# A change to a kernel

A Trainium2 kernel in Tile. Each change is traced through the code before it is run; then its result is given, and at the end why.

## The inputs

From the reference program:

~~~python
D_MODEL = 1024
BATCH = 1
SEQ = 512
DEPTH = 1
CHUNK = 64
N_META = 16
Q_BLOCK = 128
HEAD_DIM = 64
ROPE_DIM = HEAD_DIM // 4
ROPE_THETA = 500000.0
SB_HEADS = 8
DSA_HEADS = 8
KV_LATENT = 128
NOPE_DIM = HEAD_DIM - ROPE_DIM
IDX_HEADS = 8
IDX_DIM = 64
TOPK_MAX = 256
N_GROUPS = 4
EXP_PER_GROUP = 8
N_EXPERTS = N_GROUPS * EXP_PER_GROUP
TOP_E = 2
D_EXPERT = 512
EXPERT_BLOCK = 128
NORM_EPS = 1e-6
SB_W = SB_HEADS * HEAD_DIM
DSA_W = DSA_HEADS * HEAD_DIM
SPLITS = (SB_W, SB_W, SB_W, DSA_W, KV_LATENT, ROPE_DIM, IDX_HEADS * IDX_DIM, IDX_DIM, IDX_HEADS, D_MODEL, D_MODEL)
IN_WIDTH = 3 * SB_W + DSA_W + KV_LATENT + ROPE_DIM + IDX_HEADS * IDX_DIM + IDX_DIM + IDX_HEADS + 2 * D_MODEL
kernel_name = "hybrid_sb_dsa_hmoe_meta"
_drawn_inputs = setup_inputs
def setup_inputs(seed: int = 0) -> dict:
    key = jax.random.key(seed)
    ks = jax.random.split(key, 20)
    f32 = jnp.float32
    nrm = lambda k, shape, s: jax.random.normal(k, shape, f32) * s
    return {
        "x": nrm(ks[0], (BATCH, SEQ, D_MODEL), 1.0),
        "meta_tokens": nrm(ks[1], (N_META, D_MODEL), 1.0),
        "norm_mix_g": 1.0 + nrm(ks[2], (DEPTH, D_MODEL), 0.02),
        "w_in": nrm(ks[3], (DEPTH, D_MODEL, IN_WIDTH), D_MODEL ** -0.5),
        "w_uk": nrm(ks[4], (DEPTH, DSA_HEADS, KV_LATENT, NOPE_DIM), KV_LATENT ** -0.5),
        "w_uv": nrm(ks[5], (DEPTH, DSA_HEADS, KV_LATENT, HEAD_DIM), KV_LATENT ** -0.5),
        "w_up_a": nrm(ks[6], (DEPTH, SB_W, D_MODEL), SB_W ** -0.5),
        "w_up_b": nrm(ks[7], (DEPTH, DSA_W, D_MODEL), DSA_W ** -0.5),
        "w_o": nrm(ks[8], (DEPTH, D_MODEL, D_MODEL), D_MODEL ** -0.5),
        "norm_ffn_g": 1.0 + nrm(ks[9], (DEPTH, D_MODEL), 0.02),
        "w_group": nrm(ks[10], (DEPTH, D_MODEL, N_GROUPS), D_MODEL ** -0.5),
        "b_group": nrm(ks[11], (DEPTH, N_GROUPS), 0.01),
        "w_router": nrm(ks[12], (DEPTH, D_MODEL, N_EXPERTS), D_MODEL ** -0.5),
        "b_router": nrm(ks[13], (DEPTH, N_EXPERTS), 0.01),
        "w1": nrm(ks[14], (DEPTH, N_EXPERTS, D_MODEL, D_EXPERT), D_MODEL ** -0.5),
        "w3": nrm(ks[15], (DEPTH, N_EXPERTS, D_MODEL, D_EXPERT), D_MODEL ** -0.5),
        "w2": nrm(ks[16], (DEPTH, N_EXPERTS, D_EXPERT, D_MODEL), D_EXPERT ** -0.5),
        "norm_final_g": 1.0 + nrm(ks[17], (D_MODEL,), 0.02),
    }
def setup_inputs(seed=0):
    import zlib
    import numpy as np
    out = dict(_drawn_inputs(seed))
    spreads = {}
    factors = {'b_group': 3.206, 'b_router': 3.251, 'norm_final_g': 2.873}
    for name, (base, spread) in spreads.items():
        noise = np.random.default_rng([zlib.crc32(name.encode()), seed]).standard_normal(out[name].shape)
        drawn = base * np.exp(spread * noise) if base else spread * noise
        out[name] = __import__('jax').numpy.asarray(drawn.astype(out[name].dtype))
    for name, factor in factors.items():
        out[name] = (out[name] * factor).astype(out[name].dtype)
    return out
~~~

## The kernel

This version passes the check below. Parts that the changes do not touch are left out, as marked.

~~~python
from contextlib import ExitStack
import numpy as np
import concourse.bass as bass
import concourse.tile as tile
from concourse import mybir
from concourse._compat import with_exitstack
F32 = mybir.dt.float32
F32R = mybir.dt.float32r
F16 = mybir.dt.float16
BF16 = mybir.dt.bfloat16
I32 = mybir.dt.int32
U32 = mybir.dt.uint32
AF = mybir.ActivationFunctionType
ALU = mybir.AluOpType
AX = mybir.AxisListType
D = 1024
T = 512
NM = 16
NK = T + NM
NB = 4
NHEAD = 8
HD = 64
NE = 32
DE = 512
EPS = 1e-6
NEG = -1e30
SLOT = 4224
CAP = 64
MAX_OV = 16
O_QA, O_KA, O_VA, O_QB, O_CKV, O_QI, O_KI, O_GA, O_GB = 0, 512, 1024, 1536, 2048, 2192, 2704, 2776, 3800
C_ID, C_I128, C_COS, C_SIN, C_TOK, C_THR, C_TOKB, C_ONCE = 0, 128, 256, 296, 336, 344, 352, 360
C_MASK, C_ROPE, C_N = 360, 488, 616
# ... lines 33 to 54 left out
def halves(n):
    return [(0, n)] if n <= 512 else [(0, n // 2), (n // 2, n)]
GATES_A = [4, 4, 4, 4]
TOPK = [(3,), (2,), (1, 0), ()]
FAR = NE // 2 - 1
LEAD = 5
class Body:
    def __init__(self, ctx, tc, aps):
# ... lines 63 to 65 left out
        self.cp = ent(tc.tile_pool(name="cp", bufs=1))
        self.big = ent(tc.tile_pool(name="big", bufs=1))
        self.sm = ent(tc.tile_pool(name="sm", bufs=2))
        self.ps = ent(tc.tile_pool(name="ps", bufs=1, space=bass.MemoryType.PSUM))
        self.dr = ent(tc.tile_pool(name="dr", bufs=1, space=bass.MemoryType.DRAM))
        self.n = 0
        self.loads = []
        self.issued = []
        self.taken = 0
        self.how = []
        self.pre = []
        self.la = 0
        self.ahead = 4
        self.low = None
    def nm(self, s):
        self.n += 1
        return f"{s}{self.n}"
    def R(self, shape, dt=F32, s="r"):
        return self.big.tile(shape, dt, name=self.nm(s), tag="R", bufs=self.NR)
    def W(self, shape, dt=F32R, s="w"):
        return self.big.tile(shape, dt, name=self.nm(s), tag="W", bufs=self.NW)
    def P(self, shape, dt=F32, s="p"):
        return self.big.tile(shape, dt, name=self.nm(s), tag="P", bufs=self.NP)
    def A(self, shape, dt=F32, s="a"):
        return self.big.tile(shape, dt, name=self.nm(s), tag="A", bufs=self.NA)
    def H(self, shape, dt=F32, s="h"):
        return self.big.tile(shape, dt, name=self.nm(s), tag="H", bufs=self.NH)
    NR, NW, NP, NA, NH = 24, 11, 5, 4, 8
    def mm(self):
        return self.ps.tile([128, 512], F32, name=self.nm("mm"), tag="mm", bufs=5)
    def tr(self):
        return self.ps.tile([128, 512], F32, name=self.nm("tr"), tag="tr", bufs=2)
    def av(self):
        return self.ps.tile([128, 512], F32, name=self.nm("av"), tag="av", bufs=1)
    def S(self, shape, dt=F32, s="s", bufs=2, tag=None):
        return self.sm.tile(shape, dt, name=self.nm(s), tag=tag or s, bufs=bufs)
    def C(self, shape, dt=F32, s="c"):
        return self.cp.tile(shape, dt, name=self.nm(s), tag=self.nm(s), bufs=1)
    def queue(self, shape, *pieces, how=None, tile=None):
        self.loads.append((shape, pieces, tile or self.R))
        self.how.append(how or {})
    def run_ahead(self, n=None):
        want = min(len(self.loads), self.taken + (self.ahead if n is None else n))
        while len(self.issued) < want:
            shape, pieces, tile = self.loads[len(self.issued)]
            t = tile(shape, F32, "raw")
            for dst, src in pieces:
                self.nc.sync.dma_start(dst(t), src)
            self.issued.append(t)
    def take(self):
        self.run_ahead(max(self.ahead, 1))
        t = self.issued[self.taken]
        self.issued[self.taken] = None
        self.taken += 1
        self.run_ahead()
        return t
    def one(self):
        return self.pull(1)[0]
    def pull(self, k):
        while len(self.pre) < k + self.la and self.taken < len(self.loads):
            how = self.how[self.taken]
            raw = self.take()
            self.pre.append(raw if how == "raw" else self.split(raw, **how))
        r, self.pre = self.pre[:k], self.pre[k:]
        return r
    def lead(self, k=1):
        for _ in range(k):
            while self.taken < len(self.loads) and self.how[self.taken] == "raw":
                self.pre.append([self.take()])
            hi = None
            if self.taken < len(self.loads):
                raw = self.take()
                hi = self.W([128] + list(raw.shape[1:]))
                self.nc.scalar.activation(hi, raw, AF.Copy)
            self.lower()
            if hi is not None:
                self.low = raw, [hi]
                self.pre.append(self.low[1])
    def lower(self):
        if self.low:
            raw, parts = self.low
            lo = self.W([128] + list(raw.shape[1:]))
            self.nc.vector.tensor_tensor(lo, raw, parts[0].bitcast(F32), ALU.subtract)
            parts.append(lo)
            self.low = None
    def next(self):
        if not self.pre:
            self.lead()
        parts = self.pre.pop(0)
        if self.low and self.low[1] is parts:
            self.lower()
        return parts
    def split(self, raw, n=None, eng=None):
        nc = self.nc
        hi, lo = [self.W([128] + list(raw.shape[1:])) for _ in range(2)]
        r, h, l = (raw, hi, lo) if n is None else [t[:, :, :n] for t in (raw, hi, lo)]
        nc.scalar.activation(h, r, AF.Copy)
        (eng or nc.vector).tensor_tensor(l, r, h.bitcast(F32), ALU.subtract)
        return hi, lo
    def pair_split(self, hi, lo, src, scale=None):
        if scale is None:
            self.nc.scalar.activation(hi, src, AF.Copy)
            return self.nc.vector.tensor_tensor(lo, src, hi.bitcast(F32), ALU.subtract)
        else:
            self.nc.scalar.activation(hi, src, AF.Copy, scale=scale)
            self.nc.vector.scalar_tensor_tensor(lo, src, scale, hi.bitcast(F32), op0=ALU.mult, op1=ALU.subtract)
    def setup(self):
        nc, a = self.nc, self.a
# ... lines 174 to 177 left out
        self.idt = cs[:, C_ID:C_ID + 128]
        self.idb = self.C([128, 128], BF16, "idb")
        nc.vector.tensor_copy(self.idb, self.idt)
        once = self.H([128, C_N - C_ONCE], F32, "once")
        nc.scalar.dma_start(once, a["consts"][:, C_ONCE:C_N])
# ... lines 183 to 190 left out
        self.gat = [self.dr.tile([128, 8, 512], F32, name=f"gate{i}", tag=f"gate{i}") for i in range(2)]
        self.u2d = self.dr.tile([T, D], F32, name="u2d", tag="u2d")
        self.y2d = self.dr.tile([2 * T, D], F32, name="y2d", tag="y2d")
        win = a["w_in"].rearrange("(c p) n -> p c n", p=128)
        def unit(*cols, eng=None):
            for kh in range(2):
                pc, at = [], 0
                for c0, n in cols:
                    pc.append((lambda t, at=at, n=n: t[:, :, at:at + n],
                               win[:, 4 * kh:4 * kh + 4, c0:c0 + n]))
                    at += n
                self.queue([128, 4, 256], *pc, how=dict(n=at) if at < 256 else dict(eng=eng))
        def unit128(c0):
            self.queue([128, 8, 128], (lambda t: t, win[:, :, c0:c0 + 128]), how=dict(eng=nc.gpsimd) if c0 >= O_GA else None)
# ... lines 205 to 213 left out
        def gates(k):
            nonlocal n
            for i in range(n, n + k):
                unit128((O_GA if i < 8 else O_GB) + 128 * (i % 8))
            n += k
        def ups(w):
            v = a[w].rearrange("(c p) n -> p c n", p=128)
            for nh in range(2):
                for kp in range(2):
                    self.queue([128, 2, 512], (lambda t: t, v[:, 2 * kp:2 * kp + 2, 512 * nh:512 * nh + 512]))
                yield
# ... lines 225 to 243 left out
        self.expert_at = len(self.loads)
        pcs = [self.expert_pieces(a["w1"][e], a["w3"][e], a["w2"][e], i == NE - 1) for i, e in enumerate(self.experts())]
        order = []
        for e in range(NE):
            last = iter(pcs[e - 1][8:] if e > 0 else [])
            for g, (piece, c) in enumerate(zip(pcs[e][:8], self.spread(e))):
                order.append(piece)
                order += [next(last) for _ in range(c)]
        order += pcs[NE - 1][8:]
        for i, (shape, src, how) in enumerate(order):
            self.queue(shape, (lambda t: t, src), how=how, tile=self.P if 8 <= i < 8 + self.NP else None)
    def experts(self):
        return [i // 2 + 16 * (i % 2) for i in range(NE)]
    def spread(self, e):
        if e == 0:
            return [0] * 8
        return [0, 0, 1, 0, 1, 0, 1, 1] if e < NE - 1 else [0, 0, 0, 0, 0, 0, 0, 4]
    def expert_pieces(self, w1, w3, w2, cols=False):
        r = []
        for w in (w1, w3):
            v = w.rearrange("(p c) f -> p c f", p=128)
            for g in range(4):
                r.append(([128, 2, 512], v[:, 2 * g:2 * g + 2, :], None))
        v = w2.rearrange("(p c) f -> p c f", p=128)
        for g in range(4):
            if cols:
                n, c = divmod(g, 2)
                r.append(([128, 2, 512], v[:, 2 * c:2 * c + 2, 512 * n:512 * n + 512], "raw"))
            else:
                r.append(([128, 1, 1024], v[:, g:g + 1, :], "raw"))
        return r
    def rstd(self, x, rows=128):
        nc = self.nc
        junk = self.A([128, D], F32, "junk")
        ss = self.S([128, 1], F32, "ss")
        nc.scalar.activation(junk[:rows], x, AF.Square, accum_out=ss[:rows])
        ms = self.S([128, 1], F32, "ms")
        nc.vector.tensor_scalar(ms[:rows], ss[:rows], 1.0 / D, EPS, op0=ALU.mult, op1=ALU.add)
        rs = self.S([128, 1], F32, "rs")
        nc.gpsimd.tensor_tensor(rs[:rows], ms[:rows], self.nhalf[:rows], ALU.pow)
        return rs
    def warm(self):
        nc = self.nc
        z = self.H([128, 512], BF16, "zero")
        nc.vector.memset(z, 0.0)
        p = self.mm()
        for i in range(10):
            nc.tensor.matmul(p, z[:, 0:128], z, start=True, stop=True)
    def stage_u(self):
        nc, a = self.nc, self.a
# ... lines 294 to 302 left out
        for b in range(NB):
            t = self.R([128, D], F32, "x")
            nc.sync.dma_start(t, a["x"][128 * b:128 * b + 128])
            xs.append(t)
            self.run_ahead(1 if b < 2 else 0)
        self.run_ahead()
# ... lines 309 to 314 left out
        for b in range(NB + 1):
            x, rows = (xs[b], 128) if b < NB else (xm, NM)
            rs = self.rstd(x[:rows], rows)
            c0 = NM + 128 * b if b < NB else 0
            nc.vector.tensor_scalar(x[:rows], x[:rows], rs[:rows, 0:1], None, op0=ALU.mult)
            for q in range(2):
                p = self.tr()
# ... lines 322 to 334 left out
    def ust(self, c, b):
        if b < NB:
            cols = slice(NM + 128 * b, NM + 128 * b + 128)
            return self.uH[c // 2][:, c % 2, cols], self.uL[c // 2][:, c % 2, cols]
        return self.umH[:, c, :], self.umL[:, c, :]
    def proj_nat(self, blocks, n, evac):
        nc = self.nc
        w = self.pull(2)
        for i, b in enumerate(blocks):
            if i % 2 == 0:
                pt = self.mm()
            o = pt[:, 256 * (i % 2):256 * (i % 2) + n]
            for c in range(8):
                hi, lo = w[c // 4]
                sh, sl = self.ust(c, b)
                for k, (s, m) in enumerate(((sh, hi), (sh, lo), (sl, hi))):
                    nc.tensor.matmul(o, s, m[:, c % 4, :n], start=(c == 0 and k == 0), stop=(c == 7 and k == 2))
            evac(b, o)
    def proj_t(self, evac, keys=False):
        nc = self.nc
        hi, lo = self.pull(1)[0]
        for x0, x1 in [(0, 264), (264, 528)] if keys else [(NM, NK)]:
            p = self.mm()
            for c in range(8):
                uh, ul = self.uH[c // 2][:, c % 2, x0:x1], self.uL[c // 2][:, c % 2, x0:x1]
                for k, (s, m) in enumerate(((hi, uh), (hi, ul), (lo, uh))):
                    nc.tensor.matmul(p[:, :x1 - x0], s[:, c, :], m, start=(c == 0 and k == 0), stop=(c == 7 and k == 2))
            evac(x0, x1, p[:, :x1 - x0])
    def rope(self, o1, o2, x1, x2, cos, sin, shape):
# ... lines 364 to 376 left out
    def cossin(self, b0, nb):
        r = []
        for c in (C_COS, C_SIN):
            r.append(self.cs[:, c + 8 * b0:c + 8 * (b0 + nb)].rearrange("p (b f) -> p b f", b=nb))
        return r
    def stage_c(self):
# ... lines 383 to 386 left out
        def evac(b, p):
            nc.scalar.activation(cn[:, b, :] if b < NB else cm[:, 0, :], p, AF.Copy)
        self.proj_nat(list(range(5)), 216, evac)
        nc.vector.tensor_copy(self.wi, cn[:, :, 208:216])
        xt = self.P([128, 4, 2, 128], F32, "xt")
# ... lines 392 to 437 left out
    def q_pair_from_nat(self, t, g, scale):
        p = self.tr()
        for b in range(4):
            self.nc.tensor.transpose(p[:, 128 * b:128 * b + 128], t[b // 2][:, b % 2, 128 * g:128 * g + 128], self.idt)
        return self.q_pair(p, scale)
    def q_pair(self, p, scale):
        q = self.P([128, 2, 512], F32R, "Q")
        nc = self.nc
        for i, (s, d) in enumerate(((slice(0, 64), slice(64, 128)), (slice(64, 128), slice(0, 64)))):
            nc.scalar.activation(q[s, i], p[s], AF.Copy, scale=scale)
            nc.vector.scalar_tensor_tensor(q[d, i], p[s], scale, q[s, i].bitcast(F32), op0=ALU.mult, op1=ALU.subtract)
        return q
# ... lines 450 to 463 left out
    OFF = [0, 144, 416, 816]
    def stage_scores(self):
        nc = self.nc
        self.sc = self.cp.tile([128, 1344], F32, name="score", tag="score", bufs=1)
# ... lines 468 to 504 left out
    def v_tiles(self):
        v = [self.R([128, 8, 128], F32R, "V") for _ in range(4)]
        vm = self.R([128, 8, 128], F32R, "VM")
        self.nc.gpsimd.memset(vm.bitcast(F32), 0.0)
        return v, vm
    def v_put(self, v, vm, b, p, h0, nh):
        src = p.rearrange("p (h f) -> p h f", h=nh)
        if b < NB:
            self.pair_split(v[b][:, h0:h0 + nh, 0:64], v[b][:, h0:h0 + nh, 64:128], src)
        else:
            for par in range(2):
                rows = slice(64 * par, 64 * par + 64)
                t = vm[rows, h0:h0 + nh, :].rearrange("p (g r) f -> p g r f", r=2)[:, :, par, :]
                s = src[rows].rearrange("p (g r) f -> p g r f", r=2)[:, :, par, :]
                self.pair_split(t[:, :, 0:64], t[:, :, 64:128], s)
# ... lines 520 to 557 left out
    def gate_unit(self):
        u = self.gate_n
        self.gate_n += 1
        nc = self.nc
        def evac(x0, x1, p):
            s = self.H([128, 512], F32, "gst")
            nc.scalar.activation(s, p, AF.Copy)
            nc.scalar.dma_start(self.gat[u // 8][:, u % 8, :], s)
        self.proj_t(evac)
    def a_values(self):
        v, vm = self.v_tiles()
        for u in range(2):
            self.proj_nat(list(range(5)), 256, lambda b, p: self.v_put(v, vm, b, p, 4 * u, 4))
        self.va = v, vm
        self.ya = []
# ... lines 573 to 577 left out
        def evk(x0, x1, p):
            for i in range(2):
                s = slice(64 * i, 64 * i + 64)
                for d in (s, slice(64 - 64 * i, 128 - 64 * i)):
                    nc.scalar.activation(hl[i][d, 0, x0:x1], p[s], AF.Copy)
                for d in (s, slice(64 - 64 * i, 128 - 64 * i)):
                    nc.vector.tensor_tensor(hl[i][d, 1, x0:x1], p[s], hl[i][s, 0, x0:x1].bitcast(F32), ALU.subtract)
        self.proj_t(evk, keys=True)
        return qs[0], hl
    WID = [NM + 128 * (j + 1) for j in range(4)]
    PLACE = {3: (0, 0), 2: (1, 0), 1: (2, 0), 0: (2, 544)}
    LEN = [1056, 800, 832]
    def view(self, t, j):
        k, o = self.PLACE[j]
        return t[k][:, o:o + 2 * self.WID[j]].rearrange("p (i n) -> p i n", i=2)
# ... lines 593 to 639 left out
    def b_keys(self):
        nc, a = self.nc, self.a
        uk = self.A([128, 8, 128], F32, "uk")
        nc.gpsimd.memset(uk, 0.0)
        for r in range(2):
            nc.scalar.dma_start(uk[:, :, 64 * r + 16:64 * r + 64], a["w_uk"].rearrange("h c n -> c h n"))
        self.uk = self.R([128, 8, 128], F32R, "ukH"), self.R([128, 8, 128], F32R, "ukL")
        self.pair_split(self.uk[0], self.uk[1], uk)
# ... lines 648 to 684 left out
    def gate_load(self, br):
        gt = []
        for q in range(4):
            t = self.R([128, 2, 512], F32, "gate")
            self.nc.scalar.dma_start(t, self.gat[br][:, 2 * q:2 * q + 2, :])
            gt.append(t)
        for t in gt:
            self.nc.scalar.activation(t, t, AF.Tanh, scale=0.5)
        return gt
    def up_half(self, br, nh):
        nc = self.nc
        if br == 1 and nh == 0:
            self.zH, self.zL = [], []
        y = self.yb if br else self.ya
        w = self.pull(2)
        for d in range(4):
            dd = 4 * nh + d
            p = self.mm()
            for c in range(4):
                hi, lo = w[c // 2]
                wh, wl = hi[:, c % 2, 128 * d:128 * d + 128], lo[:, c % 2, 128 * d:128 * d + 128]
                for k, (s, m) in enumerate(((wh, 0), (wh, 1), (wl, 0))):
                    nc.tensor.matmul(p, s, y[c][:, m, :], start=(c == 0 and k == 0), stop=(c == 3 and k == 2))
            g = self.gt[br][dd // 2][:, dd % 2, :]
            nc.vector.scalar_tensor_tensor(g, g, 1.0, p, op0=ALU.add, op1=ALU.mult)
            if br == 1:
                o = self.gt[0][dd // 2][:, dd % 2, :]
                nc.gpsimd.tensor_tensor(o, o, g, ALU.add)
                if dd % 2 == 0:
                    self.zH.append(self.R([128, 2, 512], F32R, "zH"))
                    self.zL.append(self.R([128, 2, 512], F32R, "zL"))
                self.pair_split(self.zH[dd // 2][:, dd % 2, :], self.zL[dd // 2][:, dd % 2, :], o, 0.5)
    def stage_o(self):
        nc, a = self.nc, self.a
        self.h = []
        for b in range(NB):
            t = self.R([128, D], F32, "h")
            nc.scalar.dma_start(t, a["x"][128 * b:128 * b + 128])
            self.h.append(t)
        self.route_setup()
        self.ss = self.C([128, NB, 2], F32, "ss2")
        self.rs = self.C([128, NB], F32, "rs")
        self.X = [self.A([128, D], F32, "X") for _ in range(2)]
        for x in self.X:
            nc.gpsimd.memset(x, 0.0)
        for nh in range(2):
            w = self.pull(4)
            for b in range(NB):
                p = self.mm()
                for c in range(8):
                    hi, lo = w[c // 2]
                    sh, sl = self.zH[c // 2][:, c % 2, 128 * b:128 * b + 128], self.zL[c // 2][:, c % 2, 128 * b:128 * b + 128]
                    for k, (s, m) in enumerate(((sh, hi), (sh, lo), (sl, hi))):
                        nc.tensor.matmul(p, s, m[:, c % 2, :], start=(c == 0 and k == 0), stop=(c == 7 and k == 2))
                o = self.h[b][:, 512 * nh:512 * nh + 512]
                nc.vector.tensor_tensor(o, p, o, ALU.add)
                with self.tc.high_priority(offset=300):
                    self.router_half(b, nh, o)
        with self.tc.high_priority(offset=600):
            self.choose()
    def route_setup(self):
# ... lines 746 to 756 left out
        self.rt = self.cp.tile([128, 1344], F32, name="route", tag="score", bufs=1)
# ... lines 758 to 764 left out
        self.lm = self.rt[:, 416:544].rearrange("p (b e) -> p b e", b=NB)
        self.io512 = self.rt[:, 772:1284]
        for b in range(NB):
            nc.gpsimd.tensor_scalar(self.io512[:, 128 * b:128 * b + 128], cs[:, C_I128:C_I128 + 128],
                                    128.0 * b + 1.0, None, op0=ALU.add)
        self.br = self.rt[:, 736:772]
        nc.scalar.dma_start(self.br[:, 0:4], a["b_group"].partition_broadcast(128))
        nc.scalar.dma_start(self.br[:, 4:36], a["b_router"].partition_broadcast(128))
    def router_half(self, b, nh, h):
# ... lines 774 to 778 left out
        junk = self.A([128, 512], F32, "junk")
        nc.scalar.activation(junk, h, AF.Square, accum_out=self.ss[:, b, nh:nh + 1])
        p = self.tr()
        for i in range(4):
# ... lines 783 to 791 left out
        ms = self.S([128, 1], F32, "ms2")
        nc.vector.tensor_tensor(ms, self.ss[:, b, 0:1], self.ss[:, b, 1:2], ALU.add)
        nc.vector.tensor_scalar(ms, ms, 1.0 / D, EPS, op0=ALU.mult, op1=ALU.add)
        rs = self.rs[:, b:b + 1]
        nc.gpsimd.tensor_tensor(rs, ms, self.nhalf, ALU.pow)
        nc.vector.tensor_tensor(self.lgs[:, b, :], lp, self.lgs[:, b, :], ALU.add)
        nc.vector.scalar_tensor_tensor(self.lg[:, b, :], self.lgs[:, b, :], rs, self.br, op0=ALU.mult, op1=ALU.add)
    def choose(self):
        nc, cs = self.nc, self.cs
# ... lines 801 to 830 left out
        for b in range(NB):
            o = pp[:, 32 * b:32 * b + 32]
            nc.tensor.matmul(o, self.trib, self.os[:, b, :], start=True, stop=(b == 0))
            for bb in range(b):
                nc.tensor.matmul(o, self.onesb, self.os[:, bb, :], start=False, stop=(bb == b - 1))
        nc.vector.scalar_tensor_tensor(self.val, pp[:, 0:128].rearrange("p (b e) -> p b e", b=NB), 1.0, self.os,
                                       op0=ALU.add, op1=ALU.mult)
    def columns(self):
        nc = self.nc
        ef = self.ef.rearrange("p b k -> p (b k)")
        self.par = self.S([128, 8], F32, "par", bufs=1)
        col = self.S([128, 8], F32, "col", bufs=1)
        nc.vector.tensor_scalar(self.par, ef, 16.0, None, op0=ALU.is_ge)
        nc.vector.scalar_tensor_tensor(col, self.par, -16.0, ef, op0=ALU.mult, op1=ALU.add)
        n2 = [128, 8, 16]
        self.cb = self.H(n2, F32, "cb")
        nc.vector.tensor_tensor(self.cb, self.cs[:, C_I128:C_I128 + 16].unsqueeze(1).to_broadcast(n2), col.unsqueeze(2).to_broadcast(n2), ALU.is_equal)
    def gates(self):
        nc = self.nc
        d = self.S([128, NB, 6], F32, "gd", bufs=1)
        nc.vector.tensor_tensor(d[:, :, 0:4], self.lg[:, :, 0:4], self.gm.unsqueeze(2).to_broadcast([128, NB, 4]), ALU.subtract)
        nc.vector.tensor_tensor(d[:, :, 4:6], self.e8[:, :, 0:2], self.e8[:, :, 0:1].to_broadcast([128, NB, 2]), ALU.subtract)
        nc.scalar.activation(d, d, AF.Exp)
        return d
    def tables(self, d):
        nc, cs = self.nc, self.cs
        n8 = [128, NB, 2, 32]
        v = self.S([128, 8], F32, "v", bufs=1)
        t = self.H(n8, F32, "look")
        nc.vector.tensor_tensor(t, self.eh, self.val.unsqueeze(2).to_broadcast(n8), ALU.mult)
        nc.vector.tensor_reduce(v, t.rearrange("p b k e -> p (b k) e"), axis=AX.X, op=ALU.add)
        out = self.S([128, 8], F32, "out", bufs=1)
        nc.vector.tensor_scalar(out, v, float(CAP), 1024.0, op0=ALU.is_gt, op1=ALU.mult)
        nc.vector.scalar_tensor_tensor(v, v, -1.0, out, op0=ALU.add, op1=ALU.add)
        nc.vector.scalar_tensor_tensor(v, self.par, float(CAP), v, op0=ALU.mult, op1=ALU.add)
        s = self.S([128, NB, 2], F32, "gs2", bufs=1)
        nc.vector.tensor_reduce(s[:, :, 0], d[:, :, 0:4], axis=AX.X, op=ALU.add)
        nc.vector.tensor_reduce(s[:, :, 1], d[:, :, 4:6], axis=AX.X, op=ALU.add)
        den = self.S([128, NB], F32, "den", bufs=1)
        nc.vector.tensor_tensor(den, s[:, :, 0], s[:, :, 1], ALU.mult)
        nc.vector.reciprocal(den, den)
        self.vec = self.S([128, NB, 2, 4], F32, "vec", bufs=1)
        tok = cs[:, C_TOK:C_TOK + 8].rearrange("p (k b) -> p b k", k=2)
        nc.scalar.activation(self.vec[:, :, :, 0], tok[:, :, 0:1].to_broadcast([128, NB, 2]), AF.Copy)
        nc.scalar.activation(self.vec[:, :, :, 2], self.rs.unsqueeze(2).to_broadcast([128, NB, 2]), AF.Copy)
        nc.scalar.activation(self.vec[:, :, :, 3], tok, AF.Copy)
        nc.vector.tensor_tensor(self.vec[:, :, :, 1], d[:, :, 4:6], den.unsqueeze(2).to_broadcast([128, NB, 2]), ALU.mult)
        self.lead(2)
        io = cs[:, C_I128:C_I128 + 128]
        n = [128, 8, 4, 16]
        cv = self.H(n, F32, "cv")
        nc.vector.tensor_tensor(cv, self.cb.unsqueeze(2).to_broadcast(n),
                                self.vec.rearrange("p b k n -> p (b k) n").unsqueeze(3).to_broadcast(n), ALU.mult)
        tp = self.av()[:, 0:64]
        for q in range(2):
            rh = self.H([128, 4, 128], F32, "rowoh")
            n = [128, 4, 128]
            nc.vector.tensor_tensor(rh, io.unsqueeze(1).to_broadcast(n), v[:, 4 * q:4 * q + 4].unsqueeze(2).to_broadcast(n), ALU.is_equal)
            for k in range(4):
                i = 4 * q + k
                nc.tensor.matmul(tp, rh[:, k, :], cv[:, i].rearrange("p k n -> p (k n)"), start=(i == 0), stop=(i == 7))
        self.lead()
        swish = self.S([128, 8], F32, "swish", bufs=1)
        nc.scalar.activation(swish, self.par, AF.Silu)
        self.tab = self.C([128, 2, 16], F32, "tab")
        nc.vector.tensor_copy(self.tab.rearrange("p k n -> p (k n)"), tp[:, 0:32])
        self.rss = self.C([64, 2, 16], F32, "rss")
        for r in range(2):
            nc.vector.tensor_copy(self.rss[:, r, :], tp[64 * r:64 * r + 64, 32:48])
        it = self.S([128, 16], F32, "itab", bufs=1)
        nc.vector.tensor_scalar(it, self.tab[:, 0], 0.0, 4095.0, op0=ALU.is_equal, op1=ALU.mult)
        self.idx = self.C([128, 16], I32, "idx")
        nc.vector.scalar_tensor_tensor(self.idx, self.tab[:, 0], -1.0, it, op0=ALU.add, op1=ALU.add)
        self.idy = self.C([128, 16], I32, "idy")
        nc.vector.scalar_tensor_tensor(self.idy, tp[:, 48:64], -1.0, it, op0=ALU.add, op1=ALU.add)
# ... lines 906 to 937 left out
    def few_rows(self, val, nr):
        nc = self.nc
        n = nr * CAP
        s = self.H([128, NB, nr, CAP], BF16, "S")
        m = [128, NB, nr, CAP]
        i1 = self.cs[:, C_I128 + 1:C_I128 + 1 + CAP].unsqueeze(1).unsqueeze(1).to_broadcast(m)
        nc.vector.tensor_tensor(s, i1, val.unsqueeze(3).to_broadcast(m), ALU.is_equal)
        tp = self.av()[0:n, 0:1]
        st = [s[:, b].rearrange("p r n -> p (r n)") for b in range(NB)]
        for b in range(NB):
            for k in range(2):
                nc.tensor.matmul(tp, st[b], self.tokb[:, NB * k + b:NB * k + b + 1], start=(b + k == 0), stop=(b + k == NB))
        ix = self.S([128, 1], I32, "ixr")
        self.last_dve = nc.vector.tensor_scalar(ix[0:n], tp, 4095.0, None, op0=ALU.add)
        return st, tp, ix
    def gather(self, x, ix, n):
        self.nc.gpsimd.indirect_dma_start(
            out=x[0:n], out_offset=None, in_=self.u2d[:, :],
            in_offset=bass.IndirectOffsetOnAxis(ap=ix, axis=0), bounds_check=T - 1, oob_is_err=False)
    def clear_far(self):
        z = self.R([128, D], F32, "z")
        self.nc.gpsimd.memset(z, 0.0)
        y = self.y2d.rearrange("(p a) d -> p a d", a=8)
        for a in range(0, 8, 2):
            self.nc.sync.dma_start(y[:, a:a + 2, :], z.unsqueeze(1).to_broadcast([128, 2, D]))
    def scatter(self, y, p):
        self.nc.gpsimd.indirect_dma_start(
            out=self.y2d[:, :], out_offset=bass.IndirectOffsetOnAxis(ap=self.idy[:, p:p + 1], axis=0), in_=y,
            in_offset=None, bounds_check=2 * T - 1, oob_is_err=False)
    def fetch_far(self):
        for k in range(2):
            for b in range(NB):
                r = T * k + 128 * b
                self.nc.gpsimd.dma_start(self.h[b], self.y2d[r:r + 128, :], accum_op=ALU.add)
    def tokens(self, tk, rows):
        st = self.H([128, T], F32R, "ST")
        self.nc.gpsimd.tensor_scalar(st[0:rows], self.io512[0:rows], tk[0:rows, 0:1], None, op0=ALU.is_equal)
        return st
    def x_turn(self, x):
        nc = self.nc
        xv = x.rearrange("t (p c) -> t c p", c=8)
        ps = []
        for q in range(2):
            p = self.tr()
            for i in range(4):
                nc.tensor.transpose(p[:, 128 * i:128 * i + 128], xv[:, 4 * q + i, :], self.idt)
            ps.append(p.rearrange("p (c r n) -> p c r n", c=4, r=2))
        return ps
    def x_split(self, ps, pool):
        xs = [pool([128, 4, 2, 2, 64], F32R, "xs") for _ in range(2)]
        for r in range(2):
            for t, src in zip(xs, ps):
                i = self.pair_split(t[:, :, r, 0, :], t[:, :, r, 1, :], src[:, :, r, :])
                if r == 0:
                    self.last_xs = i
        return xs
    def up_piece(self, p, xs, par, g, hi, lo):
        for c in range(2):
            st = xs[(2 * g + c) // 4][:, (2 * g + c) % 4, par].rearrange("p s n -> p (s n)")
            self.nc.tensor.matmul(p, st, hi[:, c, :], start=(g == 0 and c == 0), stop=False)
            self.nc.tensor.matmul(p, st, lo[:, c, :], start=False, stop=(g == 3 and c == 1))
    def low_rows(self, p):
        t = self.H([64, 512], F32, "etmp")
        self.nc.scalar.activation(t, p[64:128], AF.Copy)
        return t
    def up(self, xs, par, get):
        p = self.mm()
        for g in range(4):
            self.up_piece(p, xs, par, g, *get())
        t = self.low_rows(p)
        self.nc.vector.tensor_tensor(t, p[0:64], t, ALU.add)
        return t
    def gated(self, g1, g3, rs):
        hid = self.H([64, 512], F32, "hid")
        self.nc.vector.scalar_tensor_tensor(hid, g3, rs, g1, op0=ALU.mult, op1=ALU.mult)
        return hid.rearrange("t (p c) -> t c p", c=4)
    def turned(self, hid, r):
        nc = self.nc
        p = self.tr()
        for c in range(4):
            nc.tensor.transpose(p[:, 64 * c:64 * c + 64], hid[:, c, :], self.idt[:64, :64])
        t = self.hT[r]
        nc.scalar.activation(t[:, :, 64 * r:64 * r + 64], p[:, 0:256].rearrange("p (c n) -> p c n", c=4), AF.Copy)
        return t
    def down_piece(self, ht, w2, o, c, first, last):
        for n in range(2):
            self.nc.tensor.matmul(o[n], ht[:, c, :], w2[:, 0, 512 * n:512 * n + 512], start=(first and c == 0), stop=(last and c == 3))
    def scaled(self, o, gate, y=None, cols=range(2)):
        nc = self.nc
        y = y or [self.P([128, D], F32R, "Y") for _ in range(2)]
        for n in cols:
            hi, lo = [t[:, 512 * n:512 * n + 512] for t in y]
            nc.scalar.activation(hi, o[n], AF.Copy, scale=gate)
            nc.vector.scalar_tensor_tensor(lo, o[n], gate, hi.bitcast(F32), op0=ALU.mult, op1=ALU.subtract)
        return y
    def combine(self, rows, group, after=None, cols=range(2)):
        nc = self.nc
        for b in range(NB):
            for n in cols:
                p = self.mm()
                k, last = 0, 2 * len(group) - 1
                for st, y in group:
                    for t in y:
                        nc.tensor.matmul(p, st[0:rows, 128 * b:128 * b + 128], t[0:rows, 512 * n:512 * n + 512], start=(k == 0), stop=(k == last))
                        k += 1
                h = self.h[b][:, 512 * n:512 * n + 512]
                nc.vector.tensor_tensor(h, p, h, ALU.add)
                if after:
                    after(b, n, h)
    def stage_moe(self):
        nc = self.nc
        self.hT = [self.H([128, 4, 128], F32, "hT") for _ in range(2)]
        for t in self.hT:
            nc.gpsimd.memset(t, 0.0)
        with self.tc.manual_schedule(engines={nc.tensor.engine, nc.scalar.engine, nc.vector.engine}):
            _, _, ix = self.few_rows(self.val[:, :, 0::16], 2)
            self.gather(self.X[0], ix[:, 0:1], 128)
            self.tables(self.gates())
            self.lead(2)
            xs = self.x_split(self.x_turn(self.X[0]), self.A)
            self.lead(LEAD - 3)
            hid = None
            for e in range(NE - 1):
                xs, hid = self.expert(e, xs, hid)
                if e == 5:
                    self.overflow()
            self.ending(xs, hid)
        n = nc.values_load(self.nov[0:1, 0:1], min_val=0, max_val=MAX_OV - 1)
        with self.tc.For_i(0, n, 1) as i:
            self.overflow_block(i)
    def expert(self, e, xs, hid):
        nc = self.nc
        pr, par = divmod(e, 2)
        rs = self.rss[:, par, pr:pr + 1]
        nx, ht = xs, None
        if par == 0 and pr + 1 < NE // 2:
            self.gather(self.X[(pr + 1) % 2], self.idx[:, pr + 1:pr + 2], 128)
        c = 0
        for g, k in enumerate(self.spread(e)):
            if g % 4 == 0:
                p = self.mm()
            self.up_piece(p, xs, par, g % 4, *self.next())
            if g == 1 and hid is not None:
                ht = self.turned(hid, (e - 1) % 2)
            if g % 4 == 3:
                t = self.low_rows(p)
            self.lead()
            if g % 4 == 3:
                nc.vector.tensor_tensor(t, p[0:64], t, ALU.add)
            if g == 3:
                g1 = t
                nc.scalar.activation(g1, g1, AF.Silu, scale=rs)
                if par == 1:
                    ps = self.x_turn(self.X[(pr + 1) % 2])
            if g == 5 and par == 1:
                nx = self.x_split(ps, self.A if pr % 2 else self.P)
            if g == 7:
                hid = self.gated(g1, t, rs)
            if ht is not None:
                for _ in range(k):
                    if c == 0 and e % 2 == 1:
                        self.o = [self.mm() for _ in range(2)]
                    self.down_piece(ht, self.next()[0], self.o, c, e % 2 == 1, e % 2 == 0)
                    c += 1
        if c == 4 and e % 2 == 0:
            self.far(self.o, e // 2 - 1)
        return nx, hid
    def far(self, o, p):
        gate = self.tab[:, 1, p:p + 1]
        y = self.P([128, D], F32, "far")
        self.nc.scalar.activation(y[:, 0:512], o[0], AF.Copy, scale=gate)
        self.nc.vector.tensor_scalar(y[:, 512:], o[1], gate, None, op0=ALU.mult)
        self.scatter(y, p)
    def ending(self, xs, hid):
        nc = self.nc
        p = NE // 2 - 1
        self.gf = self.A([128, D], F32, "gfin")
        nc.gpsimd.dma_start(self.gf, self.a["norm_final_g"].partition_broadcast(128))
        self.fetch_far()
        tg = self.tab[:, :, p]
        st = self.tokens(tg, 128)
        rs = self.rss[:, 1, p:p + 1]
        t = []
        for g in range(8):
            if g % 4 == 0:
                q = self.mm()
            self.up_piece(q, xs, 1, g % 4, *self.next())
            if g % 4 == 3:
                t.append(self.low_rows(q))
            self.lead()
            if g % 4 == 3:
                nc.vector.tensor_tensor(t[-1], q[0:64], t[-1], ALU.add)
            if g == 3:
                nc.scalar.activation(t[0], t[0], AF.Silu, scale=rs)
                ht = self.turned(hid, 0)
        hid = self.gated(t[0], t[1], rs)
        o = [self.mm() for _ in range(2)]
        for c in range(4):
            self.down_piece(ht, self.next()[0], o, c, True, False)
        hs = self.turned(hid, 1)
        y = [self.R([128, D], F32R, "Y") for _ in range(2)]
        self.ss = self.S([128, NB, 2], F32, "sso", bufs=1)
        self.done = []
        for n in range(2):
            cols = slice(512 * n, 512 * n + 512)
            for k in range(2):
                w2 = self.next()[0]
                for c in range(2):
                    nc.tensor.matmul(o[n], hs[:, 2 * k + c, :], w2[:, c, :], start=False, stop=(k == 1 and c == 1))
            self.scaled(o, tg[:, 1:2], y, [n])
            for b in range(NB):
                ps = self.mm() if b % 2 else self.tr()
                for j, t in enumerate(y):
                    nc.tensor.matmul(ps, st[:, 128 * b:128 * b + 128], t[:, cols], start=(j == 0), stop=(j == 1))
                h = self.h[b][:, cols]
                nc.vector.tensor_tensor(h, ps, h, ALU.add)
                self.norm(b, n, h)
    def norm(self, b, n, h):
        nc, a, ss = self.nc, self.a, self.ss
        junk = self.H([128, 512], F32, "junk")
        nc.scalar.activation(junk, h, AF.Square, scale=1.0 / 32, accum_out=ss[:, b, n:n + 1])
        if n == 0:
            nc.gpsimd.tensor_scalar(ss[:, b, 0:1], ss[:, b, 0:1], EPS, None, op0=ALU.add)
            self.done.append(self.R([128, D], F32, "out"))
            (nc.gpsimd if b < 3 else nc.vector).tensor_tensor(self.done[b][:, 0:512], h, self.gf[:, 0:512], ALU.mult)
            return
        ms = self.S([128, 1], F32, "ms2")
        nc.gpsimd.tensor_tensor(ms, ss[:, b, 1:2], ss[:, b, 0:1], ALU.add)
        rs = self.S([128, 1], F32, "rs2")
        nc.gpsimd.tensor_tensor(rs, ms, self.nhalf, ALU.pow)
        o = self.done[b]
        nc.scalar.activation(o[:, 0:512], o[:, 0:512], AF.Copy, scale=rs[:, 0:1])
        nc.vector.scalar_tensor_tensor(o[:, 512:], h, rs[:, 0:1], self.gf[:, 512:], op0=ALU.mult, op1=ALU.mult)
        nc.sync.dma_start(a["out"][128 * b:128 * b + 128, :], o)
    def overflow_block(self, i):
        nc, a, cs = self.nc, self.a, self.cs
        e = nc.sync.value_load(self.ove[0:1, bass.ds(i, 1)], min_val=0, max_val=NE - 1)
        ov = self.S([128, 2], F32, "ovi", bufs=1)
        for k in range(2):
# ... lines 1177 to 1182 left out
        gt = self.S([128, NB, 3], F32, "ovg", bufs=1)
        nc.vector.tensor_copy(gt[:, :, 1], self.rs)
        nc.vector.tensor_copy(gt[:, :, 2], cs[:, C_TOK:C_TOK + NB])
        nc.vector.tensor_tensor(t, self.val, oh.unsqueeze(1).to_broadcast(n), ALU.mult)
# ... lines 1187 to 1192 left out
        _, _, ix = self.few_rows(val.unsqueeze(2), 1)
# ... lines 1194 to 1207 left out
        def get():
            shape, src, how = next(pieces)
            t = self.R(shape, F32, "raw")
            nc.sync.dma_start(t, src)
            return t if how == "raw" else self.split(t)
        g1 = self.up(xs, 0, get)
        nc.scalar.activation(g1, g1, AF.Silu, scale=gs[0:64, 1:2])
        ht = self.turned(self.gated(g1, self.up(xs, 0, get), gs[0:64, 1:2]), 0)
        o = [self.mm() for _ in range(2)]
        for c in range(4):
            self.down_piece(ht, get(), o, c, True, True)
        y = self.scaled(o, gs[:, 0:1])
        self.done = []
        for n in range(2):
            self.combine(64, [(st, y)], self.norm, [n])
@with_exitstack
def block_kernel(ctx: ExitStack, tc: tile.TileContext, **aps):
    s = Body(ctx, tc, aps)
    s.warm()
    s.setup()
    s.stage_u()
    s.stage_c()
    s.stage_scores()
    hp = tc.high_priority
    aw = s.a_weights(*s.a_qk())
    s.a_values()
    s.clear_far()
    for g in range(4):
        if g < 3:
            nxt = s.a_weights(*s.a_qk())
        else:
            nat = s.nat_q()
            s.b_keys()
            nxt = s.b_weights(nat, 0)
        with hp(offset=100):
            s.attend(aw, *s.va, g, "ya", s.ya)
        for _ in range(GATES_A[g]):
            s.gate_unit()
        for j in TOPK[g]:
            s.stage_topk(j)
        aw = nxt
    s.b_values()
    for g in range(4):
        if g < 3:
            nxt = s.b_weights(nat, g + 1)
        with hp(offset=200):
            s.attend(aw, *s.vb, g, "yb", s.yb)
        if g == 0:
            s.gt = [s.gate_load(0)]
        if g < 2:
            s.up_half(0, g)
        aw = nxt
    s.gt.append(s.gate_load(1))
    s.up_half(1, 0)
    s.up_half(1, 1)
    s.ahead = 10
    s.stage_o()
    s.ahead = s.NR
    s.stage_moe()
_INS = ["x", "meta_tokens", "norm_mix_g", "w_in", "w_uk", "w_uv", "w_up_a", "w_up_b", "w_o", "norm_ffn_g",
        "w_group", "b_group", "w_router", "b_router", "w1", "w3", "w2", "norm_final_g"]
_LAYERED = ("norm_mix_g", "w_in", "w_uk", "w_uv", "w_up_a", "w_up_b", "w_o", "norm_ffn_g",
            "w_group", "b_group", "w_router", "b_router", "w1", "w3", "w2", "x")
def kernel(**inputs):
    import numpy as _np
    import concourse.bacc as _bacc
    from concourse.bass_utils import run_bass_kernel_spmd as _run
    nc = _bacc.Bacc("TRN2", target_bir_lowering=False, num_devices=1)
    arrays, aps = {}, {}
    for name in _INS:
        a = _np.ascontiguousarray(inputs[name])
        arrays[f"in_{name}"] = a
        ap = nc.dram_tensor(f"in_{name}", a.shape, mybir.dt.from_np(a.dtype), kind="ExternalInput").ap()
# ... lines 1281 to 1283 left out
    aps["consts"] = nc.dram_tensor("in_consts", c.shape, F32, kind="ExternalInput").ap()
    out = nc.dram_tensor("out", (1, T, D), F32, kind="ExternalOutput").ap()
    aps["out"] = out[0]
    with tile.TileContext(nc, schedule_with_timeline_sim=True) as tc:
        block_kernel(tc, **aps)
    r = _run(nc, [arrays], core_ids=[0])
    return r.results[0]["out"]
~~~

## The check

Each version is built for the chip and then run in the instruction-level simulator with its race detector on. The run must end, and the outputs must be finite and agree with the reference within bounds. A version can fail by a data race, a semaphore race, a deadlock, NaN or inf, wrong values, a read of memory that it has not written, or a refusal by the build. The simulator fills memory that was never written with NaN and refuses most reads of bytes that still belong to an earlier tile. Tile gives a tile its slot at its first write; tiles of one tag take their slots in the order in which the code first writes them, while other ready work may be reordered; a deadlock over slots is found when the kernel is built. The race detector takes semaphore waits and drains, with what follows from them, as order. Queue order serves between TensorE's matmuls and transposes, except in the row-tile case below; on another engine it does not order a compute instruction's write after an earlier compute instruction's read, whatever the distance. It also counts as data races, when nothing orders them, two engines on one PSUM bank and 32-partition quadrant, reads included; two matmuls from different row tiles of one tiling mode into one bank and quadrant; and two Pool instructions in which different Q7 cores both read or both write the same 16 partitions, the cores being counted from each operand's start partition. A wait on an engine's compute instruction covers its earlier compute instructions. Most reads of SBUF or PSUM bytes last written under another tensor's name are refused, padding included.

## Change 1, to the kernel above

~~~diff
--- before.py
+++ after.py
@@ -77,6 +77,7 @@
         self.la = 0
         self.ahead = 4
         self.low = None
+        self.lows = 0
     def nm(self, s):
         self.n += 1
         return f"{s}{self.n}"
@@ -134,6 +135,8 @@
                 self.pre.append([self.take()])
             hi = None
             if self.taken < len(self.loads):
+                if self.taken > self.expert_at + 8 + self.NP:
+                    self.ahead = self.NR - 6
                 raw = self.take()
                 hi = self.W([128] + list(raw.shape[1:]))
                 self.nc.scalar.activation(hi, raw, AF.Copy)
@@ -144,7 +147,8 @@
     def lower(self):
         if self.low:
             raw, parts = self.low
-            lo = self.W([128] + list(raw.shape[1:]))
+            self.lows += 1
+            lo = (self.W if self.lows % 6 else self.R)([128] + list(raw.shape[1:]), F32R, "lo")
             self.nc.vector.tensor_tensor(lo, raw, parts[0].bitcast(F32), ALU.subtract)
             parts.append(lo)
             self.low = None
@@ -257,7 +261,7 @@
     def spread(self, e):
         if e == 0:
             return [0] * 8
-        return [0, 0, 1, 0, 1, 0, 1, 1] if e < NE - 1 else [0, 0, 0, 0, 0, 0, 0, 4]
+        return [0, 0, 0, 1, 1, 0, 1, 1] if e < NE - 1 else [0, 0, 0, 0, 0, 0, 0, 4]
     def expert_pieces(self, w1, w3, w2, cols=False):
         r = []
         for w in (w1, w3):
@@ -845,6 +849,10 @@
         n2 = [128, 8, 16]
         self.cb = self.H(n2, F32, "cb")
         nc.vector.tensor_tensor(self.cb, self.cs[:, C_I128:C_I128 + 16].unsqueeze(1).to_broadcast(n2), col.unsqueeze(2).to_broadcast(n2), ALU.is_equal)
+    def busy(self, n):
+        p = self.mm()
+        for _ in range(n):
+            self.nc.tensor.matmul(p, self.idb, self.io512.bitcast(BF16)[:, 0:512], start=True, stop=True)
     def gates(self):
         nc = self.nc
         d = self.S([128, NB, 6], F32, "gd", bufs=1)
@@ -875,7 +883,6 @@
         nc.scalar.activation(self.vec[:, :, :, 2], self.rs.unsqueeze(2).to_broadcast([128, NB, 2]), AF.Copy)
         nc.scalar.activation(self.vec[:, :, :, 3], tok, AF.Copy)
         nc.vector.tensor_tensor(self.vec[:, :, :, 1], d[:, :, 4:6], den.unsqueeze(2).to_broadcast([128, NB, 2]), ALU.mult)
-        self.lead(2)
         io = cs[:, C_I128:C_I128 + 128]
         n = [128, 8, 4, 16]
         cv = self.H(n, F32, "cv")
@@ -889,7 +896,6 @@
             for k in range(4):
                 i = 4 * q + k
                 nc.tensor.matmul(tp, rh[:, k, :], cv[:, i].rearrange("p k n -> p (k n)"), start=(i == 0), stop=(i == 7))
-        self.lead()
         swish = self.S([128, 8], F32, "swish", bufs=1)
         nc.scalar.activation(swish, self.par, AF.Silu)
         self.tab = self.C([128, 2, 16], F32, "tab")
@@ -965,10 +971,13 @@
             out=self.y2d[:, :], out_offset=bass.IndirectOffsetOnAxis(ap=self.idy[:, p:p + 1], axis=0), in_=y,
             in_offset=None, bounds_check=2 * T - 1, oob_is_err=False)
     def fetch_far(self):
-        for k in range(2):
-            for b in range(NB):
+        self.back = []
+        for b in range(NB):
+            for k in range(2):
+                t = self.R([128, D], F32, "back")
                 r = T * k + 128 * b
-                self.nc.gpsimd.dma_start(self.h[b], self.y2d[r:r + 128, :], accum_op=ALU.add)
+                self.nc.gpsimd.dma_start(t, self.y2d[r:r + 128, :])
+                self.back.append((self.h[b], t))
     def tokens(self, tk, rows):
         st = self.H([128, T], F32R, "ST")
         self.nc.gpsimd.tensor_scalar(st[0:rows], self.io512[0:rows], tk[0:rows, 0:1], None, op0=ALU.is_equal)
@@ -1052,10 +1061,12 @@
         with self.tc.manual_schedule(engines={nc.tensor.engine, nc.scalar.engine, nc.vector.engine}):
             _, _, ix = self.few_rows(self.val[:, :, 0::16], 2)
             self.gather(self.X[0], ix[:, 0:1], 128)
+            self.busy(12)
             self.tables(self.gates())
-            self.lead(2)
+            self.busy(24)
+            self.lead(LEAD - 1)
             xs = self.x_split(self.x_turn(self.X[0]), self.A)
-            self.lead(LEAD - 3)
+            self.lead()
             hid = None
             for e in range(NE - 1):
                 xs, hid = self.expert(e, xs, hid)
@@ -1077,13 +1088,14 @@
             if g % 4 == 0:
                 p = self.mm()
             self.up_piece(p, xs, par, g % 4, *self.next())
-            if g == 1 and hid is not None:
+            if g == 2 and hid is not None:
                 ht = self.turned(hid, (e - 1) % 2)
             if g % 4 == 3:
                 t = self.low_rows(p)
+                nc.vector.tensor_tensor(t, p[0:64], t, ALU.add)
+            if g == 7:
+                hid = self.gated(g1, t, rs)
             self.lead()
-            if g % 4 == 3:
-                nc.vector.tensor_tensor(t, p[0:64], t, ALU.add)
             if g == 3:
                 g1 = t
                 nc.scalar.activation(g1, g1, AF.Silu, scale=rs)
@@ -1091,8 +1103,6 @@
                     ps = self.x_turn(self.X[(pr + 1) % 2])
             if g == 5 and par == 1:
                 nx = self.x_split(ps, self.A if pr % 2 else self.P)
-            if g == 7:
-                hid = self.gated(g1, t, rs)
             if ht is not None:
                 for _ in range(k):
                     if c == 0 and e % 2 == 1:
@@ -1131,13 +1141,15 @@
                 nc.scalar.activation(t[0], t[0], AF.Silu, scale=rs)
                 ht = self.turned(hid, 0)
         hid = self.gated(t[0], t[1], rs)
+        for h, back in self.back:
+            nc.vector.tensor_tensor(h, back, h, ALU.add)
         o = [self.mm() for _ in range(2)]
         for c in range(4):
             self.down_piece(ht, self.next()[0], o, c, True, False)
         hs = self.turned(hid, 1)
         y = [self.R([128, D], F32R, "Y") for _ in range(2)]
         self.ss = self.S([128, NB, 2], F32, "sso", bufs=1)
-        self.done = []
+        self.done, self.ends = [], []
         for n in range(2):
             cols = slice(512 * n, 512 * n + 512)
             for k in range(2):
@@ -1152,6 +1164,8 @@
                 h = self.h[b][:, cols]
                 nc.vector.tensor_tensor(h, ps, h, ALU.add)
                 self.norm(b, n, h)
+        for b, h in self.ends:
+            self.norm_end(b, h)
     def norm(self, b, n, h):
         nc, a, ss = self.nc, self.a, self.ss
         junk = self.H([128, 512], F32, "junk")
@@ -1161,6 +1175,9 @@
             self.done.append(self.R([128, D], F32, "out"))
             (nc.gpsimd if b < 3 else nc.vector).tensor_tensor(self.done[b][:, 0:512], h, self.gf[:, 0:512], ALU.mult)
             return
+        self.ends.append((b, h))
+    def norm_end(self, b, h):
+        nc, a, ss = self.nc, self.a, self.ss
         ms = self.S([128, 1], F32, "ms2")
         nc.gpsimd.tensor_tensor(ms, ss[:, b, 1:2], ss[:, b, 0:1], ALU.add)
         rs = self.S([128, 1], F32, "rs2")
@@ -1217,9 +1234,11 @@
         for c in range(4):
             self.down_piece(ht, get(), o, c, True, True)
         y = self.scaled(o, gs[:, 0:1])
-        self.done = []
+        self.done, self.ends = [], []
         for n in range(2):
             self.combine(64, [(st, y)], self.norm, [n])
+        for b, h in self.ends:
+            self.norm_end(b, h)
 @with_exitstack
 def block_kernel(ctx: ExitStack, tc: tile.TileContext, **aps):
     s = Body(ctx, tc, aps)
@@ -1262,7 +1281,7 @@
     s.up_half(1, 1)
     s.ahead = 10
     s.stage_o()
-    s.ahead = s.NR
+    s.ahead = s.NR - 1
     s.stage_moe()
 _INS = ["x", "meta_tokens", "norm_mix_g", "w_in", "w_uk", "w_uv", "w_up_a", "w_up_b", "w_o", "norm_ffn_g",
         "w_group", "b_group", "w_router", "b_router", "w1", "w3", "w2", "norm_final_g"]
~~~

### Trace

1. The diff, in order.
   - `self.lows`: a Python counter.
   - `lead`: sets `self.ahead = self.NR - 6` (18) once `taken > expert_at + 13`.
   - `lower`: every sixth `lo` tile moves from tag W to tag R.
   - `spread`: w2 pieces move to g = 3, 4, 6, 7.
   - `busy`: n matmuls into an mm bank, reading `idb` and `io512` seen as BF16.
   - `tables`: three leads removed.
   - `fetch_far`: eight plain DMAs into eight R tiles instead of accumulating ones into `h`.
   - `stage_moe`: `busy(12)`, `busy(24)`, then `lead(4)` and `lead()`.
   - `expert`: `turned` at g = 2; the add and `gated` come before `lead`.
   - `ending`: eight vector adds of `back` into `h`.
   - `norm` is split into `norm` and `norm_end`, with list `ends`; the overflow block gets the same.
   - `block_kernel`: `s.ahead = s.NR - 1`, that is 23.

2. Tag R has `NR = 24` slots. Which R tiles live through the expert phase? `stage_o` allocates `t = self.R([128, D], F32, "h")` four times, and `ending` still adds into `self.h[b]`. Four slots are held throughout, leaving 20. Each raw piece is also R, except `tile=self.P if 8 <= i < 8 + self.NP`, which is relative pieces 8 to 12.

3. How do raw pieces get issued? `take` raises `taken`, then `run_ahead()` issues until `len(issued) = taken + ahead`. These first writes stand in the code before the `hi` activation and before `self.lower()` of the same `lead`. Slots of one tag are given in code order, so the R `lo` of that lead stands behind every raw issued so far.

4. Before the change, with ahead 24, were 25 R tiles wanted? After piece 6 is taken, untaken pieces are 7 to 30, 24 of them, 5 in P, so 19 in R. With raws 5 and 6 and four h tiles the demand is 25. The last raw DMA only waits: `lo` of piece 5 was a W tile, so the subtraction runs, raw 5 is released, and the DMA gets its slot. That version closes.

5. The first leads after the change, numbered from `expert_at`, assuming earlier loads are all consumed by `stage_o`'s pulls.
   - Lead 1: takes 0, no lower. Issued up to index 23.
   - Lead 2: takes 1, lowers 0, `lows = 1`, W.
   - Leads 3, 4, 5: lower 1, 2, 3; `lows` = 2, 3, 4, all W.
   - These five come from `lead(LEAD - 1)` and `lead()`.
   - Lead 6, expert 0 at g = 0: takes 5, lowers 4, `lows = 5`, W.
   - Lead 7, expert 0 at g = 1: takes 6, lowers 5, `lows = 6`. `6 % 6` is 0, so `lo` is an R tile.

6. W pressure up to there. After lead 5 there are five hi and four lo, 9 of 11. Lead 6 adds two, 11. Lead 7's hi waits for piece 0's matmuls. Those need only `xs`, hi 0 and lo 0, all earlier in code, so TensorE frees them. No stall comes from W.

7. R at lead 7. `taken` is 7, `ahead` is still 23 since 7 > 13 is false, so indices 0 to 29 are issued. Untaken pieces are 7 to 29, 23 of them. Less 8 to 12 in P, 18 are in R. Raw 6 is held, because its own lo is made in lead 8. Raw 5 is held, because it is the source of the subtraction now being issued. Sum: 4 + 18 + 1 + 1 = 24. The `lo` tile needs a 25th.

8. Can any of the 24 be released first?
   - Raw 5 is released after `tensor_tensor(lo, raw, ...)`, which waits for the slot.
   - Raw 6 is released after the next lower, later on VectorE, whose order `manual_schedule` fixes.
   - Raws 7 and 13 to 29 are released only after later leads, whose lows follow on the same engine.
   - The h tiles last until `ending`.
   - Could `lo` go ahead of raw 29? Raw 29's `dma_start` stands earlier in code, and one tag's first writes keep code order.

   Nothing frees a slot: the subtraction waits on itself.

9. Does the drop to 18 rescue a later case? It acts only once `taken` exceeds 13, after this point. Even in steady state 4 h + 18 untaken + 2 raws + lo is 25, before any w2 raw in `pre`. So the count fails there too, and the early failure is not an accident of the P window.

10. `busy`: `io512` is 512 fp32 columns of `self.rt`, all written by the four `tensor_scalar` of `route_setup`. BF16 view columns 0 to 511 are the first 256 words, values 1 to 256, whose halves are finite. `idb` is written in `setup`. One matmul output is 512 fp32, one bank, and the result is never read. The operands are both BF16 in SBUF, legal for TensorE.

11. `fetch_far`: each `back` tile is written whole by its DMA from `y2d` rows, which `clear_far` and `scatter` write first; Tile tracks the DRAM tile. The adds read `back` and `h`, both SBUF, and are ordered before the later PSUM adds by dependency. The old accumulating DMAs' ordering is replaced by these dependencies.

12. `expert` order: with `turned` at g = 2 the first w2 use is at g = 3, so `ht` exists. `order` and the loop both use `spread(e)`, so pieces match. `gated` reads `g1` after the Silu at g = 3. The hT rewrite two experts later follows its readers by dependency.

13. `norm_end` runs after both `n` trips; `ss[:, b, 1:2]` has been written by then and `done[b]` exists for all four blocks. `ms2` and `rs2` are written before they are read. Values are unchanged.

14. Weighing: steps 10 to 13 show no fault in the printed lines. Step 7 gives a circular wait on tag R on every schedule that keeps the code order of first writes and VectorE's fixed order: 24 slots held, the 25th needed to release any of them. It would be met while the kernel is built, before any simulated access. The forecast is a deadlock over slots at the sixth `lo`.

Verdict before the run: it deadlocks (chance of passing: 9 in 100).

### Result

The version deadlocked.

~~~text
DeadlockException: Deadlock detected!
Tile lo1073_5417 (needed by I-5418, InstTensorTensor from kernel.py::152) is waiting for a slot of tag 'R' of pool 'big' (bufs=24); all of that tag's slots are held by h897_4702, h898_4704, h899_4706, h900_4708, raw1039_5327, raw1040_5329, raw1041_5331, raw1042_5333, raw1043_5335, raw1044_5337, raw1045_5339, raw1046_5341, raw1047_5343, raw1048_5345, raw1049_5347, raw1051_5351, raw1054_5357, raw1057_5363, raw1064_5389, raw1068_5403, raw1071_5413, raw928_4765, raw955_4947, raw958_4953.
If the tiles on a line above must be live at the same time, raise bufs= for their tag or give some of them another tag.
  line 1306, in kernel: with tile.TileContext(nc, schedule_with_timeline_sim=True) as tc:
~~~

## Trying a fix

Step 7 found it: `lo1073` is the sixth `lo`, and the message's 24 holders are four `h` and twenty `raw` tiles. Step 9 adds that 18 stays too many. Both windows must leave room, the later one also for four w2 raws: 4 + 13 + 2 + 4 + 1 = 24.

~~~diff
--- before.py
+++ after.py
@@ -137,5 +137,5 @@
             if self.taken < len(self.loads):
                 if self.taken > self.expert_at + 8 + self.NP:
-                    self.ahead = self.NR - 6
+                    self.ahead = self.NR - 11
                 raw = self.take()
                 hi = self.W([128] + list(raw.shape[1:]))
@@ -1282,5 +1282,5 @@
     s.ahead = 10
     s.stage_o()
-    s.ahead = s.NR - 1
+    s.ahead = s.NR - 6
     s.stage_moe()
 _INS = ["x", "meta_tokens", "norm_mix_g", "w_in", "w_uk", "w_uv", "w_up_a", "w_up_b", "w_o", "norm_ffn_g",
~~~

The sixth `lo` now meets 4 + 13 + 2 tiles, the twelfth 4 + 18 + 1, since piece 11 and the first w2 raw lie in P; later ones meet at most 23. At `fetch_far` the demand can reach 25, but the last `back` waits only for a subtraction whose `lo` is a W tile. The unprinted `overflow` and faults behind the deadlock are the remaining risk. Chance of passing: 83 in 100.

The patched version passed the check.

The pass confirms that every slot wait now ends, the unprinted `overflow` included, and that the values hold; the patched version was not run on a chip. The patch cures the fault and keeps every sixth `lo` in R. It gives up five pieces of read-ahead in each window. The two hunks were not run apart, so the need for 13 rests on the count alone.

## Why change 1 failed

The deciding rule comes from the statement of the check: tiles of one tag are first written in code order. A `lo` in R therefore cannot pass the raw loads issued before it. Before the change every `lo` lay in W, so a raw DMA that found R full could wait for the subtraction without blocking it.

On a chip. The build stops while the instructions are being ordered, so no program exists and nothing reaches a chip.

The trace in hindsight. The forecast of the trace was right, and step 7 decided it. One reason in step 8 is false in part: of raws 13 to 29, pieces 14, 17, 19, 24, 26 and 29 are w2 pieces marked "raw", which `lower` never touches. They are released by the `down_piece` matmuls, which need `hT` and so a later `gated` on VectorE, and the conclusion stands. Step 5 assumed that earlier loads were consumed; the message agrees with that. Step 9's steady-state count, 4 + 18 + 2 + 1 = 25, also recounts, but its failure was not run. The doubts closed in steps 10 to 13 (`busy`, `fetch_far`, the new `expert` order, `norm_end`) are borne out by the check, because the patched version keeps all of them and passes.

To carry over. When a computed tile moves into the tag that its read-ahead source tiles fill, count long-lived tiles, issued but untaken loads outside other tags, and the raws still held at that instruction. If they fill `bufs`, and none of them can be freed before the instruction that writes the new tile, the build deadlocks.
